# A change to a kernel

A Trainium2 kernel in Tile for eight cores. Each change is traced through the code before it is run; then its result is given, and at the end why.

## The inputs

From the reference program:

~~~python
D_MODEL = 1024
BATCH = 1
SEQ = 1024
DEPTH = 1
N_Q_HEADS = 8
N_KV_HEADS = 2
HEAD_DIM = 64
Q_GROUP = N_Q_HEADS // N_KV_HEADS
ATTN_WIDTH = N_Q_HEADS * HEAD_DIM
KV_WIDTH = N_KV_HEADS * HEAD_DIM
WINDOW = 128
BLOCK = 128
N_BUCKETS = 32
MAX_DISTANCE = 128
NEG_INF = -1e30
SSM_WIDTH = D_MODEL // 2
SSM_GROUP = 16
SSM_GROUPS = SSM_WIDTH // SSM_GROUP
SSM_STATE = 64
DT_MIN = 1e-3
DT_MAX = 1e-1
N_BRANCHES = 2
D_FF = 4 * D_MODEL
IN_WIDTH = ATTN_WIDTH + 2 * KV_WIDTH + SSM_WIDTH + N_BRANCHES * D_MODEL
SPLITS = (ATTN_WIDTH, ATTN_WIDTH + KV_WIDTH, ATTN_WIDTH + 2 * KV_WIDTH,
          ATTN_WIDTH + 2 * KV_WIDTH + SSM_WIDTH, ATTN_WIDTH + 2 * KV_WIDTH + SSM_WIDTH + D_MODEL)
RMS_EPS = 1e-6
kernel_name = "hybrid_swa_sink_s5_gated_block"
_drawn_inputs = setup_float32
def setup_float32(seed: int = 0) -> dict:
    key = jax.random.key(0)
    ks = jax.random.split(key, 24)
    f32 = jnp.float32
    nrm = lambda k, shape, scale: jax.random.normal(k, shape, f32) * scale
    n_idx = jnp.arange(SSM_STATE, dtype=f32)
    return {
        "x": jax.random.normal(ks[0], (BATCH, SEQ, D_MODEL), f32),
        "norm_mix_pre": 1.0 + nrm(ks[1], (DEPTH, D_MODEL), 0.05),
        "norm_mix_post": 1.0 + nrm(ks[2], (DEPTH, D_MODEL), 0.05),
        "norm_mlp_pre": 1.0 + nrm(ks[3], (DEPTH, D_MODEL), 0.05),
        "norm_mlp_post": 1.0 + nrm(ks[4], (DEPTH, D_MODEL), 0.05),
        "w_in": nrm(ks[5], (DEPTH, D_MODEL, IN_WIDTH), D_MODEL ** -0.5),
        "rel_bias": nrm(ks[6], (N_BUCKETS, N_Q_HEADS), 0.5),
        "sinks": nrm(ks[7], (DEPTH, N_Q_HEADS), 0.5),
        "lam_re": -0.5 + nrm(ks[8], (DEPTH, SSM_GROUPS, SSM_STATE), 0.02),
        "lam_im": math.pi * n_idx + nrm(ks[9], (DEPTH, SSM_GROUPS, SSM_STATE), 0.02),
        "log_dt": jax.random.uniform(ks[10], (DEPTH, SSM_GROUPS), f32,
                                     math.log(DT_MIN), math.log(DT_MAX)),
        "b_re": nrm(ks[11], (DEPTH, SSM_GROUPS, SSM_STATE, SSM_GROUP), SSM_GROUP ** -0.5),
        "b_im": nrm(ks[12], (DEPTH, SSM_GROUPS, SSM_STATE, SSM_GROUP), SSM_GROUP ** -0.5),
        "c_re": nrm(ks[13], (DEPTH, SSM_GROUPS, SSM_GROUP, SSM_STATE), SSM_STATE ** -0.5),
        "c_im": nrm(ks[14], (DEPTH, SSM_GROUPS, SSM_GROUP, SSM_STATE), SSM_STATE ** -0.5),
        "d_skip": nrm(ks[15], (DEPTH, SSM_WIDTH), 1.0),
        "w_glu": nrm(ks[16], (DEPTH, SSM_WIDTH, SSM_WIDTH), SSM_WIDTH ** -0.5),
        "w_attn_branch": nrm(ks[17], (DEPTH, ATTN_WIDTH, D_MODEL), ATTN_WIDTH ** -0.5),
        "w_ssm_branch": nrm(ks[18], (DEPTH, SSM_WIDTH, D_MODEL), SSM_WIDTH ** -0.5),
        "w_out": nrm(ks[19], (DEPTH, D_MODEL, D_MODEL), D_MODEL ** -0.5),
        "w_ff_in": nrm(ks[20], (DEPTH, D_MODEL, D_FF), D_MODEL ** -0.5),
        "w_ff_out": nrm(ks[21], (DEPTH, D_FF, D_MODEL), D_FF ** -0.5),
    }
def setup_float32(seed=0):
    import zlib
    import numpy as np
    out = dict(_drawn_inputs(seed))
    spreads = {}
    factors = {'sinks': 23.348, 'lam_re': 64.0, 'b_re': 2.729, 'b_im': 2.8, 'c_re': 2.741, 'c_im': 2.772}
    for name, (base, spread) in spreads.items():
        noise = np.random.default_rng([zlib.crc32(name.encode()), seed]).standard_normal(out[name].shape)
        drawn = base * np.exp(spread * noise) if base else spread * noise
        out[name] = __import__('jax').numpy.asarray(drawn.astype(out[name].dtype))
    for name, factor in factors.items():
        out[name] = (out[name] * factor).astype(out[name].dtype)
    return out
def setup_inputs():
    return {k: jnp.asarray(v).astype(jnp.bfloat16) for k, v in setup_float32(0).items()}
~~~

## The kernel

This version passes the check below.

~~~python
import math
import numpy as np
import concourse.bass as bass
from concourse import mybir
from concourse.kernels.custom_comms import mesh
F32 = mybir.dt.float32
BF = mybir.dt.bfloat16
ACT = mybir.ActivationFunctionType
ALU = mybir.AluOpType
AX = mybir.AxisListType
GROUPS = [list(range(8))]
ALL = ("core_a", "core_b", "hbm")
EPS = 1e-6
NA = 34
NJ = NA + 2
NK = NJ + 128
MAGIC = 12582912.0
TAGS = {
    "oall0": "wu", "oall1": "wq", "fb": "wg0",
    "wo0": "cw1_w0", "wo1": "cw1_w1", "wo2": "cv1_w0", "wo3": "cv1_w1",
    "cv2_w0": "cv1_w0", "cv2_w1": "cv1_w1", "cw2_w0": "cw1_w0", "cw2_w1": "cw1_w1",
    "ang": "wf1", "rnd": "wf2", "o2": "bias", "trig": "wf1b",
    "x1b": "wb", "h2": "gs", "ob": "wa", "tg2": "x_halo", "zT": "x_halo", "x1t": "pr",
    "fa0": "ma", "fa1": "x_halo",
}
H2A, FT, FR = ("wu", "wq"), ("wu", "wq"), ("wab", "wsb")
def input_shard_spec():
    return {
        "w_ff_in": (None, None, ALL), "w_ff_out": (None, ALL, None),
    }
def _bf16(a):
    import ml_dtypes
    return np.asarray(a, np.float32).astype(ml_dtypes.bfloat16)
def _consts():
    ident = np.eye(128, dtype=np.float32)
    zg = np.zeros((128, 4, 240), np.float32)
    for g in range(4):
        for c in range(16):
            zg[16 * g + c, g, 112 + c] = 1.0
    zt = np.zeros((128, 8, 112), np.float32)
    for t in range(8):
        for c in range(16):
            zt[16 * t + c, t, 48 + c] = 1.0
    m = np.zeros(NK, np.float32)
    off = np.zeros((128, NK), np.float32)
    m[0:8] = m[8:16] = np.arange(7, -1, -1)
    m[16:25] = m[25:34] = np.arange(9)
    m[NA:NA + 2] = 1
    m[NJ:] = 8 * np.arange(128)
    for half, (a1, a2, q1, q2) in enumerate(((.25, .5, .25, .5), (0., .25, .5, .75))):
        r = slice(64 * half, 64 * half + 64)
        off[r, 0:8] = a1
        off[r, 8:16] = a2
        off[r, 16:25] = q1
        off[r, 25:34] = q2
        off[r, NA] = .25
    mo = np.stack([np.broadcast_to(m, (128, NK)), off], 1)
    d = 255 - np.arange(384)
    dd = np.maximum(d, 1).astype(np.float32)
    big = 16 + (np.log(dd / np.float32(16)) / np.float32(math.log(8)) * np.float32(16)).astype(np.int32)
    big = np.minimum(big, 31)
    bk = np.where(np.maximum(d, 0) < 16, np.maximum(d, 0), big)
    oh = np.zeros((33, 384), np.float32)
    ok = (d >= 0) & (d < 128)
    oh[bk[ok], np.nonzero(ok)[0]] = 1.0
    oh[32, ~ok] = -1e30
    selc = np.zeros((8, 128, 48), np.float32)
    for s in range(8):
        for g in range(4):
            for a in range(3):
                selc[s, 32 * a + 8 * g + s, 4 * a + g] = 1.0
        for k in range(16):
            selc[s, 96 + k, 12 + k] = 1.0
            selc[s, 16 * s + k, 32 + k] = 1.0
        selc[s, :, 28] = -1e30 if s == 0 else 0.0
    zsel = np.zeros((128, 240), np.float32)
    for r in range(8):
        for t in range(16):
            zsel[16 * r + t, 112 + t] = 1.0
    return ident, zg, zt, mo, oh, selc, zsel
def kernel(tc, ins, outs):
    nc = tc.nc
    ident_n, zg_n, zt_n, mo_n, oh_n, selc_n, zsel_n = _consts()
    ident_d = nc.inline_tensor(_bf16(ident_n), "c_ident")
    flip_d = nc.inline_tensor(_bf16(ident_n[::-1].copy()), "c_flip")
    zg_d = nc.inline_tensor(_bf16(zg_n.reshape(128, -1)), "c_zg")
    zt_d = nc.inline_tensor(_bf16(zt_n.reshape(128, -1)), "c_zt")
    mo_d = nc.inline_tensor(_bf16(mo_n.reshape(128, -1)), "c_mo")
    oh_d = nc.inline_tensor(_bf16(oh_n), "c_oh")
    selc_d = nc.inline_tensor(_bf16(selc_n), "c_selc")
    zsel_d = nc.inline_tensor(_bf16(zsel_n), "c_zsel")
    vec_d = nc.dram_tensor("bias_vec", [8, 384], BF)
    pid = nc.partition_id()
    SYNC = mybir.DependencyInfo(mybir.DependencyClass.Sync, mybir.DependencyReason.DATA)
    import contextlib
    with contextlib.ExitStack() as st:
        cp = st.enter_context(tc.sbuf_pool(name="cp", bufs=1))
        early = contextlib.ExitStack()
        ps_m = early.enter_context(tc.psum_pool(name="ps_m", bufs=8))
        def bank(name, dt=F32, pool=None):
            return (pool or ps_m).tile([128, 512 if dt == F32 else 1024], dt, name=name, tag="ps")
        def T(shape, dt, name):
            return cp.tile(shape, dt, name=name, tag=TAGS.get(name, name))
        def half(tags, name):
            r = []
            for i, tg in enumerate(tags):
                t = cp.tile([128, 2, 2, 8, 128], BF, name=f"{name}{i}", tag=TAGS.get(tg, tg))
                r += [t[:, 0], t[:, 1]]
            return r
        V, G, S, P = nc.vector, nc.gpsimd, nc.scalar, nc.tensor
        ET = mybir.EngineType
        st.enter_context(tc.manual_schedule(engines={ET.PE, ET.DVE, ET.Activation, ET.SP, ET.Pool}))
        x2 = ins["x"][0]
        x_own = T([128, 1024], BF, "x_own")
        x_halo = T([128, 1024], BF, "x_halo")
        ident = T([128, 128], BF, "ident")
        selc = T([128, 48], BF, "selc")
        pt_in = T([96, 128], BF, "pt_in")
        g_in = T([16, 128], BF, "g_in")
        ldt = T([128, 4], BF, "ldt")
        def mine(n, pat, **kw):
            return ins[n][0].rearrange(pat, s=8, **kw)[bass.ds(pid, 1)].squeeze(0)
        nc.sync.dma_start(out=x_own[:], in_=x2[bass.ds(pid * 128, 128), :])
        nc.scalar.dma_start(out=ident[:], in_=ident_d[:, :])
        nc.scalar.dma_start(out=pt_in[0:32, :].rearrange("g (a p) -> g a p", a=2),
                            in_=ins["lam_re"][0].unsqueeze(1).to_broadcast([32, 2, 64]))
        nc.scalar.dma_start(out=pt_in[32:64, :].rearrange("g (a p) -> g a p", a=2),
                            in_=ins["lam_im"][0].unsqueeze(1).to_broadcast([32, 2, 64]))
        for i, n in enumerate(("norm_mix_pre", "norm_mlp_pre")):
            nc.gpsimd.dma_start(out=g_in[8 * i:8 * i + 8, :], in_=ins[n][0].rearrange("(k p) -> k p", p=128))
        nc.gpsimd.dma_start(out=pt_in[64:96, :].rearrange("g (s c) -> g s c", s=8),
                            in_=ins["d_skip"][0].rearrange("(g c) -> g c", c=16).unsqueeze(1).to_broadcast([32, 8, 16]))
        S.preload_act_table_set("natural_log_exp_and_others")
        nc.sync.dma_start(out=selc[:], in_=selc_d[bass.ds(pid, 1)].squeeze(0))
        nc.sync.dma_start(out=ldt[:], in_=mine("log_dt", "(g s) -> s g").partition_broadcast(128))
        wu = T([128, 8, 512], BF, "wu")
        wkv = T([128, 8, 256], BF, "wkv")
        wq = T([128, 8, 512], BF, "wq")
        wg = [T([128, 8, 512], BF, f"wg{i}") for i in range(2)]
        wgB = T([128, 2, 8, 512], BF, "wgB")
        wg += [wgB[:, 0], wgB[:, 1]]
        wglu = T([128, 4, 512], BF, "wglu")
        wab = T([128, 4, 1024], BF, "wab")
        wsb = T([128, 4, 1024], BF, "wsb")
        win = ins["w_in"][0]
        chain = []
        def wload(out, in_):
            i = nc.sync.dma_start(out=out, in_=in_)
            if len(chain) >= 4:
                tc.add_manual_dep(i.ins, chain[-4].name, SYNC, reason="order of loads")
            chain.append(i.ins)
        def wcols(out, src, c0, n, parts):
            for a in range(parts):
                k = 8 // parts
                wload(out[:, a * k:(a + 1) * k, :],
                      src[a * k * 128:(a + 1) * k * 128, c0:c0 + n].rearrange("(k p) c -> p k c", p=128))
        mo = T([128, 2, NK], BF, "mo")
        bt = [T([128, 4, 16], BF, f"bt{i}") for i in range(2)]
        call = T([128, 2, 4, 64], BF, "call")
        relb = T([33, 8], BF, "relb")
        oh = T([33, 384], BF, "oh")
        def wcol(out, src, c0, n, a, parts):
            k = 8 // parts
            wload(out[:, a * k:(a + 1) * k, :],
                  src[a * k * 128:(a + 1) * k * 128, c0:c0 + n].rearrange("(k p) c -> p k c", p=128))
        def load_b(t, n, h):
            nc.sync.dma_start(out=t[64 * h:64 * h + 64], in_=mine(n, "(g s) p c -> s p g c"))
        def load_c(i, n):
            nc.sync.dma_start(out=call[:, i], in_=ins[n][0].rearrange("g c p -> (g c) p").rearrange("(j q) p -> q j p", q=128))
        sk = T([128, 8], BF, "sk")
        flip = T([128, 128], BF, "flip")
        wcol(wu, win, 768, 512, 0, 4)
        wcol(wu, win, 768, 512, 1, 4)
        nc.sync.dma_start(out=mo[:].rearrange("p a j -> p (a j)"), in_=mo_d[:, :])
        wcol(wu, win, 768, 512, 2, 4)
        load_b(bt[0], "b_re", 0)
        wcol(wu, win, 768, 512, 3, 4)
        load_b(bt[0], "b_re", 1)
        wload(x_halo[:], x2[bass.ds(((pid + 7) % 8) * 128, 128), :])
        load_b(bt[1], "b_im", 0)
        load_c(0, "c_re")
        load_b(bt[1], "b_im", 1)
        wcol(wkv, win, 512, 256, 0, 2)
        load_c(1, "c_im")
        nc.sync.dma_start(out=relb[0:32, :], in_=ins["rel_bias"][:, :])
        wcol(wkv, win, 512, 256, 1, 2)
        nc.sync.dma_start(out=oh[:], in_=oh_d[:, :])
        wcol(wq, win, 0, 512, 0, 4)
        nc.sync.dma_start(out=sk[:], in_=ins["sinks"][0].partition_broadcast(128))
        wcol(wq, win, 0, 512, 1, 4)
        nc.sync.dma_start(out=flip[:], in_=flip_d[:, :])
        wcol(wq, win, 0, 512, 2, 4)
        def tt(eng, out, a, b, op):
            return eng.tensor_tensor(out, a, b, op)
        fl = lambda a: a.rearrange("p g k -> p (g k)")
        epst = T([128, 1], F32, "epst")
        mhalf = T([128, 1], F32, "mhalf")
        lnhalf = T([128, 1], F32, "lnhalf")
        ones = T([128, 128], F32, "ones")
        wz = T([128, 512], BF, "wz")
        V.memset(wz[:], 0.0)
        def warm(n):
            wmp = bank("wmp")
            for _ in range(n):
                P.matmul(wmp[:], wz[:, 0:128], wz[:], start=True, stop=True)
        warm(9)
        zg = T([64, 4, 240], BF, "zg")
        zt = T([128, 8, 112], BF, "zt")
        G.memset(zg[:], 0.0)
        G.memset(zt[:], 0.0)
        G.tensor_copy(zg[:, :, 112:128], ident[0:64, 0:64].rearrange("p (g c) -> p g c", g=4))
        G.tensor_copy(zt[:, :, 48:64], ident[:].rearrange("p (t c) -> p t c", t=8))
        V.memset(epst[:], EPS)
        V.memset(ones[:], 1.0)
        V.memset(lnhalf[:], math.log(0.5))
        V.memset(relb[32:33, :], 1.0)
        V.memset(mhalf[:], -0.5)
        Bpad = T([128, 4, 15, 16], BF, "Bpad")
        Epad = T([128, 4, 16, 16], BF, "Epad")
        Rt = T([128, 4, 128], F32, "Rt")
        gc = T([128, 4, 128], BF, "gc")
        gg = T([128, 4, 128], BF, "gg")
        for ap in (Bpad[:], Epad[:, :, 0:7, :], Rt[:, :, 0:1], gc[:, :, 0:1], gg[:, :, 0:1]):
            V.memset(ap, 0.0)
        junk = T([128, 1024], BF, "junk")
        dt = T([128, 4], F32, "dt")
        ss = T([128, 1], F32, "rs_ss")
        rs = T([128, 1], F32, "rs")
        gtp = bank("gtp")
        P.matmul(gtp[:, 0:16], g_in[:], ident[0:16, 0:16], start=True, stop=True)
        gpre = T([128, 16], F32, "gpre")
        V.tensor_copy(gpre[:], gtp[:, 0:16])
        gmix, gmlp = gpre[:, 0:8], gpre[:, 8:16]
        S.activation(junk[:], x_own[:], ACT.Square, accum_out=ss[:])
        S.activation(dt[:], ldt[:], ACT.Exp)
        S.activation(rs[:], ss[:], ACT.Ln, bias=epst[:], scale=1.0 / 1024)
        S.activation(rs[:], rs[:], ACT.Exp, scale=-0.5)
        hT = T([128, 8, 128], BF, "hT")
        tp = bank("hT_tp", BF)
        for k in range(8):
            P.transpose(tp[:, 128 * k:128 * k + 128], x_own[:, 128 * k:128 * k + 128], ident[:])
        for q in range(2):
            tt(V, hT[:, 4 * q:4 * q + 4, :], tp[:, 512 * q:512 * q + 512].rearrange("p (k t) -> p k t", k=4),
               gmix[:, 4 * q:4 * q + 4].unsqueeze(2).to_broadcast([128, 4, 128]), ALU.mult)
        ptp = bank("ptp")
        P.matmul(ptp[:, 0:12], pt_in[:], selc[0:96, 0:12], start=True, stop=True)
        pt = T([128, 12], F32, "pt")
        V.tensor_copy(pt[:], ptp[:, 0:12])
        lr, li, dcol = pt[:, 0:4], pt[:, 4:8], pt[:, 8:12]
        warm(5)
        lrdt = T([128, 4], F32, "lrdt")
        phi = T([128, 4], F32, "phi")
        tw = T([128, 4], F32, "tw")
        drs = T([128, 128], F32, "drs")
        V.tensor_scalar(drs[:], ident[:], rs[:], None, ALU.mult)
        tt(V, phi[:], li, dt[:], ALU.mult)
        tt(V, lrdt[:], lr, dt[:], ALU.mult)
        V.tensor_scalar(phi[:], phi[:], 1.0 / (2 * math.pi), None, ALU.mult)
        marg = T([128, 4, NA], F32, "marg")
        tt(V, marg[:], mo[:, 0, 0:NA].unsqueeze(1).to_broadcast([128, 4, NA]),
           lrdt[:].unsqueeze(2).to_broadcast([128, 4, NA]), ALU.mult)
        V.tensor_scalar(tw[:], phi[:], MAGIC, MAGIC, ALU.add, ALU.subtract)
        rbp = bank("rbp")
        P.matmul(rbp[:, 0:128], ones[:], drs[:], start=True, stop=True)
        rsb = T([128, 128], F32, "rsb")
        V.tensor_copy(rsb[:], rbp[:, 0:128])
        mag = T([128, 4, NA], F32, "mag")
        S.activation(mag[:], marg[:], ACT.Exp)
        S.preload_act_table(ACT.Sin)
        tt(V, phi[:], phi[:], tw[:], ALU.subtract)
        trig = T([128, 4, NJ], F32, "trig")
        CS = T([128, 2, 4, 128], F32, "CS")
        ang = T([128, 4, NK], F32, "ang")
        rnd = T([128, 4, NK], F32, "rnd")
        Ct, St = CS[:, 0], CS[:, 1]
        TWO_PI = 2 * math.pi * (1 - 1e-6)
        for g in range(4):
            V.scalar_tensor_tensor(ang[:, g, 0:NJ], mo[:, 0, 0:NJ], phi[:, g:g + 1], mo[:, 1, 0:NJ], ALU.mult, ALU.add)
        V.tensor_scalar(rnd[:, :, 0:NJ], ang[:, :, 0:NJ], MAGIC, MAGIC, ALU.add, ALU.subtract)
        tt(V, ang[:, :, 0:NJ], ang[:, :, 0:NJ], rnd[:, :, 0:NJ], ALU.subtract)
        S.activation(trig[:], ang[:, :, 0:NJ], ACT.Sin, scale=TWO_PI)
        up = [bank(f"up{g}") for g in range(4)]
        for k in range(8):
            for g in range(4):
                P.matmul(up[g][:, 0:128], wu[:, k, 128 * g:128 * g + 128], hT[:, k, :], start=(k == 0), stop=(k == 7))
        sm = T([128, 12, 4], F32, "sm")
        ar, ai, den, t0, t1, fr, fi, nr = [sm[:, i, :] for i in range(8)]
        tt(V, t0, lr, lr, ALU.mult)
        tt(V, t1, li, li, ALU.mult)
        tt(V, den, t0, t1, ALU.add)
        V.reciprocal(den, den)
        a8, r8 = ang[:, :, NJ:NK], rnd[:, :, NJ:NK]
        for g in range(4):
            G.tensor_scalar(a8[:, g], mo[:, 0, NJ:NK], phi[:, g:g + 1], None, ALU.mult)
        u_own = T([128, 4, 8, 16], BF, "u_own")
        for g in range(4):
            tt(V, u_own[:, g], up[g][:, 0:128].rearrange("p (k s) -> p s k", s=8),
               rsb[:].rearrange("p (k s) -> p s k", s=8), ALU.mult)
        uT = T([64, 8, 128], BF, "uT")
        mesh.tile_mesh_alltoall_device(tc, uT[:], u_own[:].rearrange("p g s k -> p g (s k)"), "R (S c) g t -> S (g c) R t",
                                       sizes=dict(c=16), replica_groups=GROUPS)
        G.tensor_scalar(r8, a8, MAGIC, MAGIC, ALU.add, ALU.subtract)
        tt(G, a8, a8, r8, ALU.subtract)
        warm(4)
        ctp = bank("ctp")
        for i in range(2):
            for j in range(4):
                for h in range(2):
                    P.matmul(ctp[64 * h:64 * h + 64, 64 * i + 16 * j:64 * i + 16 * j + 16], call[:, i, j, :], selc[:, 32:48], start=True, stop=True)
        cT = T([128, 2, 4, 16], F32, "cT")
        S.copy(cT[:].rearrange("p a g c -> p (a g c)"), ctp[:, 0:128])
        pw = T([128, 4, NA], F32, "pw")
        tt(V, pw[:], trig[:, :, 0:NA], mag[:], ALU.mult)
        vp_ = bank("biasvec")
        P.matmul(vp_[0:8, 0:384], relb[:], oh[:], start=True, stop=True)
        bvec = T([8, 384], BF, "bvec")
        S.copy(bvec[:], vp_[0:8, 0:384])
        bias = T([128, 8, 256], BF, "bias")
        wcol(wq, win, 0, 512, 3, 4)
        wcol(wg[0], win, 1280, 512, 0, 4)
        wcol(wg[0], win, 1280, 512, 1, 4)
        nc.sync.dma_start(out=vec_d[:, :], in_=bvec[:])
        wcol(wg[0], win, 1280, 512, 2, 4)
        wcol(wg[0], win, 1280, 512, 3, 4)
        for a in range(2):
            wload(wab[64 * a:64 * a + 64], ins["w_attn_branch"][0][256 * a:256 * a + 256].rearrange("(j d) c -> d j c", d=64))
        nc.sync.dma_start(out=bias[:], in_=bass.AP(vec_d, 0, [[1, 128], [384, 8], [1, 256]]))
        wload(wglu[:], ins["w_glu"][0].rearrange("(k p) o -> p k o", p=128))
        wcols(wg[1], win, 1280 + 512, 512, 4)
        for a in range(4):
            wload(wsb[:, a, :], ins["w_ssm_branch"][0][128 * a:128 * a + 128])
        wcols(wg[2], win, 1280 + 1024, 512, 4)
        wcols(wg[3], win, 1280 + 1536, 512, 4)
        m1 = mag[:, :, 6]
        tt(V, ar, m1, trig[:, :, NA], ALU.mult)
        tt(V, ai, m1, trig[:, :, NA + 1], ALU.mult)
        V.tensor_scalar(nr, ar, -1.0, None, ALU.add)
        tt(V, fi, ai, lr, ALU.mult)
        tt(V, t1, ai, li, ALU.mult)
        tt(V, t0, nr, lr, ALU.mult)
        tt(V, ar, nr, li, ALU.mult)
        tt(V, fr, t0, t1, ALU.add)
        tt(V, fi, fi, ar, ALU.subtract)
        tt(V, fr, fr, den, ALU.mult)
        tt(V, fi, fi, den, ALU.mult)
        A1, A2, Q1, Q2 = pw[:, :, 0:8], pw[:, :, 8:16], pw[:, :, 16:25], pw[:, :, 25:34]
        F1 = T([128, 4, 8], F32, "F1")
        F2 = T([128, 4, 8], F32, "F2")
        ft = T([128, 2, 4, 8], F32, "ft")
        b8 = lambda a: a.unsqueeze(2).to_broadcast([128, 4, 8])
        tt(V, F1[:], A1, b8(fr), ALU.mult)
        tt(V, ft[:, 0], A2, b8(fi), ALU.mult)
        tt(V, F2[:], A2, b8(fr), ALU.mult)
        tt(V, ft[:, 1], A1, b8(fi), ALU.mult)
        tt(V, F1[:], F1[:], ft[:, 0], ALU.add)
        tt(V, F2[:], F2[:], ft[:, 1], ALU.subtract)
        def cmul(eng, out, X1, Y1, X2, Y2, op, n, name):
            bx = lambda a: a.unsqueeze(3).to_broadcast([128, 4, n, 16])
            by = lambda a: a.unsqueeze(2).to_broadcast([128, 4, n, 16])
            w0 = T([128, 4, n, 16], F32, name + "_w0")
            w1 = T([128, 4, n, 16], F32, name + "_w1")
            tt(eng, w0[:], bx(X1), by(Y1), ALU.mult)
            tt(eng, w1[:], bx(X2), by(Y2), ALU.mult)
            tt(eng, out, w0[:], w1[:], op)
        BR, BI = bt[0][:], bt[1][:]
        V1 = T([128, 4, 8, 16], BF, "V1")
        V2 = T([128, 4, 8, 16], BF, "V2")
        W2 = T([128, 4, 8, 16], BF, "W2")
        cmul(G, Epad[:, :, 7:16, :], Q1, cT[:, 0], Q2, cT[:, 1], ALU.add, 9, "cw1")
        G.tensor_copy(Rt[:, :, 1:128], mag[:, :, 24:25].to_broadcast([128, 4, 127]))
        cmul(G, W2[:], Q2[:, :, 1:9], cT[:, 0], Q1[:, :, 1:9], cT[:, 1], ALU.subtract, 8, "cw2")
        cmul(V, V1[:], F1[:], BR, F2[:], BI, ALU.add, 8, "cv1")
        V.tensor_copy(Bpad[:, :, 7, :], V1[:, :, 7, :])
        rs8 = T([128, 1], F32, "rs8")
        V.tensor_scalar(rs8[:], rs[:], 0.125, None, ALU.mult)
        hTh = T([128, 8, 128], BF, "hTh")
        tph = bank("hTh_tp", BF)
        for k in range(8):
            P.transpose(tph[:, 128 * k:128 * k + 128], x_halo[:, 128 * k:128 * k + 128], ident[:])
        warm(4)
        kv = [T([128, 256], BF, f"kv{i}") for i in range(2)]
        def keys(i, h, r):
            kp = bank(f"kp{i}")
            for k in range(8):
                P.matmul(kp[:, 0:256], h[:, k, :], wkv[:, k, :], start=(k == 0), stop=(k == 7))
            S.activation(kv[i][:], kp[:, 0:256], ACT.Copy, scale=r[:])
        S.activation(Ct, a8, ACT.Sin, scale=TWO_PI / 2)
        S.activation(Ct, Ct, ACT.Square)
        S.activation(St, a8, ACT.Sin, scale=TWO_PI)
        Up = bank("Up")
        for g in range(4):
            if g == 2:
                warm(2)
            for s in range(8):
                P.matmul(Up[:, 128 * g:128 * g + 128], zg[0:64, g, 112 - 16 * s:240 - 16 * s], uT[:, :, 16 * s:16 * s + 16],
                         start=(s == 0), stop=(s == 7))
        U = T([128, 4, 128], BF, "U")
        S.copy(fl(U[:]), Up[:])
        vp = bank("vp", BF)
        Vt = []
        def vtrans(i, v):
            for g in range(4):
                P.transpose(vp[:, 512 * i + 128 * g:512 * i + 128 * g + 128], v[:, g].rearrange("p s c -> p (s c)"), ident[:])
            vt = T([128, 4, 128], BF, f"Vt{i}")
            S.copy(fl(vt[:]), vp[:, 512 * i:512 * i + 512])
            Vt.append(vt)
        def vmul(i):
            vv = bank(f"v{i}p")
            for g in range(4):
                P.matmul(vv[:, 128 * g:128 * g + 128], Vt[i][:, g, :], U[:, g, :], start=True, stop=True)
            return vv
        vtrans(0, V1)
        cmul(V, V2[:], F1[:], BI, F2[:], BR, ALU.subtract, 8, "cv2")
        V.tensor_scalar(Ct, Ct, -2.0, 1.0, ALU.mult, ALU.add)
        keys(1, hT, rs)
        vtrans(1, V2)
        dg = T([128, 4, 128], BF, "dg")
        for g in range(4):
            V.tensor_scalar(dg[:, g, :], ident[:], dcol[:, g:g + 1], None, ALU.mult)
        hTs = T([128, 8, 128], BF, "hTs")
        V.scalar_tensor_tensor(hTs[:], hT[:], 0.5, rsb[:].unsqueeze(1).to_broadcast([128, 8, 128]), ALU.mult, ALU.mult)
        v1p = vmul(0)
        v2p = vmul(1)
        S.preload_act_table(ACT.Gelu_apprx_tanh)
        tz = bank("tz")
        Mt = T([128, 4, 128], BF, "Mt")
        for g in range(4):
            o = tz[:, 128 * g:128 * g + 128]
            P.matmul(o, dg[:, g, :], ident[:], start=True, stop=False)
            for s in range(8):
                P.matmul(o, Bpad[:, g, 7 - s:15 - s, :].rearrange("p s c -> p (s c)"),
                         Epad[:, g, 7 - s:15 - s, :].rearrange("p s c -> p (s c)"), start=False, stop=(s == 7))
        rsh_ss = T([128, 1], F32, "rsh_ss")
        rsh_v = T([128, 1], F32, "rsh_v")
        rsh = T([128, 1], F32, "rsh")
        for k in range(8):
            S.activation(hTh[:, k, :], tph[:, 128 * k:128 * k + 128], ACT.Copy, scale=gmix[:, k:k + 1])
        S.copy(fl(Mt[:]), tz[:])
        S.activation(junk[:], x_halo[:], ACT.Square, accum_out=rsh_ss[:])
        r3 = lambda a: a.rearrange("p (g k) -> p g k", g=4)
        wa = T([128, 4, 128], F32, "wa")
        wb = T([128, 4, 128], F32, "wb")
        tt(V, wa[:], r3(v1p[:]), Ct, ALU.mult)
        tt(V, wb[:], r3(v2p[:]), St, ALU.mult)
        tt(V, wa[:], wa[:], wb[:], ALU.add)
        gs = T([128, 4, 128], F32, "gs")
        V.tensor_tensor_scan(fl(gs[:]), fl(Rt[:]), fl(wa[:]), 0.0, ALU.mult, ALU.add)
        tt(V, gc[:, :, 1:128], gs[:, :, 0:127], Ct[:, :, 0:127], ALU.mult)
        tt(V, gg[:, :, 1:128], gs[:, :, 0:127], St[:, :, 0:127], ALU.mult)
        V.tensor_scalar(rsh_v[:], rsh_ss[:], 1.0 / 1024, EPS, ALU.mult, ALU.add)
        G.tensor_tensor(rsh[:], rsh_v[:], mhalf[:], ALU.pow)
        V.tensor_scalar(bias[:, :, 0:128], bias[:, :, 0:128], selc[:, 28:29], None, ALU.add)
        qp = bank("qp")
        for k in range(8):
            P.matmul(qp[:], hT[:, k, :], wq[:, k, :], start=(k == 0), stop=(k == 7))
        warm(1)
        yp = bank("yp")
        z = T([128, 4, 128], BF, "z")
        keys_h = lambda: keys(0, hTh, rsh)
        for g in range(4):
            o = yp[:, 128 * g:128 * g + 128]
            P.matmul(o, Mt[:, g, :], U[:, g, :], start=True, stop=False)
            P.matmul(o, Epad[:, g, 8:16, :].rearrange("p s c -> p (s c)"), gc[:, g, :], start=False, stop=False)
            P.matmul(o, W2[:, g].rearrange("p s c -> p (s c)"), gg[:, g, :], start=False, stop=True)
        S.activation(fl(z[:]), yp[:], ACT.Gelu_apprx_tanh)
        q_sb = T([128, 4, 2, 64], BF, "q_sb")
        S.activation(q_sb[:], qp[:].rearrange("p (a j d) -> p j a d", a=2, j=4), ACT.Copy, scale=rs8[:])
        keys_h()
        zp = [bank("zp0"), bank("zp1")]
        zT = T([64, 1024], BF, "zT")
        zTv = zT[:].rearrange("p (k t) -> p t k", t=8)
        for q in range(2):
            for t in range(4 * q, 4 * q + 4):
                for g in range(4):
                    P.matmul(zp[q][0:64, 128 * (t % 4):128 * (t % 4) + 128], zt[:, t, 48 - 16 * g:112 - 16 * g], z[:, g, :],
                             start=(g == 0), stop=(g == 3))
        V.tensor_copy(zTv[:, 0:4, :], zp[0][0:64, :].rearrange("p (t k) -> p t k", t=4))
        V.tensor_copy(zTv[:, 4:8, :], zp[1][0:64, :].rearrange("p (t k) -> p t k", t=4))
        zr = T([128, 4, 128], BF, "zr")
        mesh.tile_mesh_alltoall_device(tc, zr[:], zT[:], "R (g c) (S t) -> S (R c) g t", sizes=dict(g=4, c=16, t=128),
                                       replica_groups=GROUPS)
        qkp = bank("qkp", BF)
        for i in range(2):
            P.transpose(qkp[:, 512 + 128 * i:640 + 128 * i], kv[i][:, 0:128], ident[:])
        for j in range(4):
            P.transpose(qkp[:, 128 * j:128 * j + 128], q_sb[:, j].rearrange("p a d -> p (a d)"), ident[:])
        qkT = T([128, 6, 128], BF, "qkT")
        S.copy(qkT[:].rearrange("p j t -> p (j t)"), qkp[:, 0:768])
        S.preload_act_table(ACT.Exp)
        sinks = T([128, 8], F32, "sinks")
        V.tensor_copy(sinks[:], sk[:])
        mx = T([128, 8], F32, "mx")
        nm = T([128, 8], F32, "nm")
        sums = T([128, 8], F32, "sums")
        gt = T([128, 4, 512], BF, "gt")
        def gate(i):
            gp = bank(f"gp{i}")
            for m in range(4):
                for k in range(8):
                    P.matmul(gp[:, 128 * m:128 * m + 128], wg[i][:, k, 128 * m:128 * m + 128], hTs[:, k, :], start=(k == 0), stop=(k == 7))
            return gp
        def gate_t(i, gp):
            S.activation(gt[:, i, :], gp[:], ACT.Tanh)
        pr = T([128, 4, 2, 256], BF, "pr")
        for n in range(4):
            b = bank(f"sp{n}")
            a = n // 2
            for i in range(2):
                j = 2 * (n % 2) + i
                o = b[:, 256 * i:256 * i + 256]
                P.matmul(o, flip[:], bias[:, 2 * n + i, :], start=True, stop=False)
                P.matmul(o, qkT[64 * a:64 * a + 64, j, :], qkT[64 * a:64 * a + 64, 4:6, :].rearrange("p i t -> p (i t)"),
                         start=False, stop=True)
            V.tensor_reduce(mx[:, 2 * n:2 * n + 2], b[:].rearrange("p (a k) -> p a k", a=2), AX.X, ALU.max)
            c = slice(2 * n, 2 * n + 2)
            tt(V, mx[:, c], mx[:, c], sinks[:, c], ALU.max)
            V.tensor_scalar(nm[:, c], mx[:, c], -1.0, None, ALU.mult)
            for h in (2 * n, 2 * n + 1):
                S.activation(pr[:, h % 4, h // 4, :], b[:, 256 * (h % 2):256 * (h % 2) + 256], ACT.Exp, bias=nm[:, h:h + 1], accum_out=sums[:, h:h + 1])
        es = T([128, 8], F32, "es")
        tt(V, es[:], sinks[:], nm[:], ALU.add)
        S.activation(es[:], es[:], ACT.Exp)
        gp0 = gate(0)
        tt(V, sums[:], sums[:], es[:], ALU.add)
        V.reciprocal(sums[:], sums[:])
        for a in range(2):
            for j in range(4):
                h = j + 4 * a
                V.tensor_scalar(pr[:, j, a, :], pr[:, j, a, :], sums[:, h:h + 1], None, ALU.mult)
        gate_t(0, gp0)
        glp = bank("glp")
        for m in range(4):
            for k in range(4):
                P.matmul(glp[:, 128 * m:128 * m + 128], wglu[:, k, 128 * m:128 * m + 128], zr[:, k, :], start=(k == 0), stop=(k == 3))
        tg = T([128, 4, 128], BF, "tg")
        S.activation(fl(tg[:]), glp[:], ACT.Tanh, scale=0.5)
        prT = T([128, 2, 2, 4, 128], BF, "prT")
        for i in range(2):
            pp = bank(f"pp{i}", BF)
            for a in range(2):
                for j in range(4):
                    n = a * 4 + j
                    P.transpose(pp[:, 128 * n:128 * n + 128], pr[:, j, a, 128 * i:128 * i + 128], ident[:])
            (S.copy if i else V.tensor_copy)(prT[:, i].rearrange("p a j t -> p (a j t)"), pp[:])
        gp1 = gate(1)
        op = bank("op")
        for a in range(2):
            for i in range(2):
                P.matmul(op[64 * a:64 * a + 64, :], kv[i][:, 128 + 64 * a:192 + 64 * a], prT[:, i, a].rearrange("p j t -> p (j t)"),
                         start=(i == 0), stop=(i == 1))
        z2 = T([128, 4, 128], BF, "z2")
        V.scalar_tensor_tensor(fl(z2[:]), fl(tg[:]), 1.0, fl(zr[:]), ALU.add, ALU.mult)
        aT = T([128, 4, 128], BF, "aT")
        V.tensor_copy(fl(aT[:]), op[:])
        gate_t(1, gp1)
        ma = T([128, 2, 512], BF, "ma")
        mg = T([128, 2, 512], BF, "mg")
        tg2 = T([128, 2, 512], BF, "tg2")
        ysp = []
        for n in range(2):
            yb = bank(f"ys{n}")
            for m in range(4):
                c = 512 * n + 128 * m
                for g in range(4):
                    P.matmul(yb[:, 128 * m:128 * m + 128], wsb[:, g, c:c + 128], z2[:, g, :], start=(g == 0), stop=(g == 3))
            ysp.append(yb)
        for n in range(2):
            yb = bank(f"ya{n}")
            for m in range(4):
                c = 512 * n + 128 * m
                for j in range(4):
                    P.matmul(yb[:, 128 * m:128 * m + 128], wab[:, j, c:c + 128], aT[:, j, :], start=(j == 0), stop=(j == 3))
            V.scalar_tensor_tensor(ma[:, n, :], gt[:, n, :], 1.0, yb[:], ALU.add, ALU.mult)
        for n in range(2):
            gate_t(2 + n, gate(2 + n))
            V.tensor_scalar(tg2[:, n, :], gt[:, 2 + n, :], 0.5, 0.5, ALU.mult, ALU.add)
            tt(V, mg[:, n, :], tg2[:, n, :], ysp[n][:], ALU.mult)
            tt(V, mg[:, n, :], mg[:, n, :], ma[:, n, :], ALU.add)
        S.preload_act_table_set("natural_log_exp_and_others")
        gpost = T([128, 1024], BF, "gpost")
        gq = T([128, 256], BF, "gq")
        zsel = T([128, 240], BF, "zsel")
        wo = [T([128, 2, 1024], BF, f"wo{i}") for i in range(4)]
        wf1 = T([128, 8, 512], BF, "wf1")
        wf2 = T([128, 4, 1024], BF, "wf2")
        for a in range(4):
            wload(wo[a][:], ins["w_out"][0][256 * a:256 * a + 256].rearrange("(k p) c -> p k c", p=128))
        wload(gpost[:], ins["norm_mix_post"][0].partition_broadcast(128))
        wload(zsel[:], zsel_d[:, :])
        wcols(wf1, ins["w_ff_in"][0], 0, 512, 4)
        for a in range(4):
            wload(wf2[:, a, :], ins["w_ff_out"][0][128 * a:128 * a + 128])
        for q in range(4):
            nc.sync.dma_start(out=gq[32 * q:32 * q + 32, :], in_=ins["norm_mlp_post"][0][256 * q:256 * q + 256].partition_broadcast(32))
        mT = mg[:].rearrange("p n (m t) -> p (n m) t", t=128)
        s2 = T([128, 2], F32, "s2")
        wop = [bank("wop0"), bank("wop1")]
        def wout(n, k):
            P.matmul(wop[n][:], mT[:, k, :], wo[k // 2][:, k % 2, 512 * n:512 * n + 512], start=(k == 0), stop=(k == 7))
        for n in range(2):
            for k in range(4):
                wout(n, k)
        for n in range(2):
            for k in range(4, 8):
                wout(n, k)
            S.activation(junk[:, 0:512], wop[n][:], ACT.Square, accum_out=s2[:, n:n + 1])
        s2s = T([128, 1], F32, "s2s")
        tt(V, s2s[:], s2[:, 0:1], s2[:, 1:2], ALU.add)
        roh = T([128, 1], F32, "roh")
        S.activation(roh[:], s2s[:], ACT.Ln, bias=epst[:], scale=0.25 / 1024)
        S.activation(roh[:], roh[:], ACT.Exp, bias=lnhalf[:], scale=-0.5)
        warm(8)
        x1 = T([128, 1024], BF, "x1b")
        x1t = T([128, 1024], BF, "x1t")
        ss3 = T([128, 2], F32, "ss3")
        x1p = bank("x1p", BF)
        h2 = T([128, 8, 128], BF, "h2")
        for n in range(2):
            c = slice(512 * n, 512 * n + 512)
            V.scalar_tensor_tensor(x1t[:, c], wop[n][:], roh[:], gpost[:, c], ALU.mult, ALU.mult)
            tt(V, x1[:, c], x1t[:, c], x_own[:, c], ALU.add)
            for k in range(4 * n, 4 * n + 4):
                P.transpose(x1p[:, 128 * k:128 * k + 128], x1[:, 128 * k:128 * k + 128], ident[:])
        for q in range(4):
            o, i_ = h2[:, 2 * q:2 * q + 2, :].rearrange("p k t -> p (k t)"), x1p[:, 256 * q:256 * q + 256]
            if q < 3:
                S.copy(o, i_)
            else:
                V.tensor_copy(o, i_)
        x1q = T([128, 4, 256], BF, "x1q")
        for h in range(2):
            xqp = bank(f"xqp{h}")
            for pi in (2 * h, 2 * h + 1):
                for q in range(4):
                    P.matmul(xqp[32 * q:32 * q + 32, 256 * (pi % 2):256 * (pi % 2) + 256], ident[:, 32 * pi:32 * pi + 32],
                             x1[:, 256 * q:256 * q + 256], start=True, stop=True)
            S.copy(x1q[:, 2 * h:2 * h + 2, :].rearrange("p a c -> p (a c)"), xqp[:])
        gs1 = T([128, 32], F32, "gs1")
        gsum = T([128, 128], F32, "gsum")
        vals = T([128, 4, 2], F32, "vals")
        V.memset(vals[:], 0.0)
        V.tensor_reduce(gs1[:], ident[:].rearrange("p (q t) -> p t q", q=4), AX.X, ALU.add)
        V.tensor_copy(gsum[:].rearrange("p (q t) -> p q t", q=4), gs1[:].unsqueeze(1).to_broadcast([128, 4, 32]))
        for k in range(8):
            V.tensor_scalar(wf1[:, k, :], wf1[:, k, :], gmlp[:, k:k + 1], None, ALU.mult)
        for n in range(2):
            c = slice(512 * n, 512 * n + 512)
            S.activation(junk[:, c], x1[:, c], ACT.Square, accum_out=ss3[:, n:n + 1])
        ss3s = T([128, 1], F32, "ss3s")
        tt(V, ss3s[:], ss3[:, 0:1], ss3[:, 1:2], ALU.add)
        lnsq = T([128, 1], F32, "lnsq")
        sq = T([128, 1], F32, "sq")
        S.activation(lnsq[:], ss3s[:], ACT.Ln, bias=epst[:], scale=1.0 / 1024)
        S.activation(sq[:], lnsq[:], ACT.Exp, scale=-1.0)
        for pi in range(4):
            r = slice(32 * pi, 32 * pi + 32)
            V.tensor_scalar(vals[r, pi, 0:1], lnsq[r], -1.0, None, ALU.mult)
            V.tensor_scalar(vals[r, pi, 1:2], sq[r], sq[r], 1.0 / 1024, ALU.mult, ALU.mult)
        h2a = half(H2A, "h2a")
        warm(8)
        with tc.collective(replica_groups=GROUPS, shared_outs=h2a, sems=4) as cc:
            for i in range(4):
                inc = cc.remote_dma_broadcast_einops(h2a[i], h2[:, 2 * i:2 * i + 2, :], remote_sem=cc.sems[i], repeat="R p a t -> S p a R t")
                cc.wait_inc(cc.sems[i], inc, acquire=[h2a[i]])
        early.close()
        fb = T([128, 4, 8, 8, 16], BF, "fb")
        with tc.psum_pool(name="ps_f", bufs=8, reuse_waits="tile") as pf:
            fps = [[bank(f"f{m}{n}", F32, pf) for n in range(2)] for m in range(4)]
            def ff1(k, m, n):
                P.matmul(fps[m][n][:], wf1[:, k, 128 * m:128 * m + 128],
                         h2a[k // 2][:, k % 2, 4 * n:4 * n + 4, :].rearrange("p r t -> p (r t)"), start=(k == 0), stop=(k == 7))
            for k in range(6):
                for m in range(4):
                    for n in range(2):
                        ff1(k, m, n)
            for m in range(4):
                for n in range(2):
                    ff1(6, m, n)
                    ff1(7, m, n)
                    fa = T([128, 512], BF, f"fa{n}")
                    S.activation(fa[:], fps[m][n][:], ACT.Relu)
                    fv = fa[:].rearrange("p (s b t) -> p s b t", s=4, b=8)
                    tt(V, fb[:, m, :, 4 * n:4 * n + 4, :].rearrange("p b s t -> p s b t"), fv, fv, ALU.mult)
        ps_o = st.enter_context(tc.psum_pool(name="ps_o", bufs=4, reuse_waits="tile"))
        ps_e = st.enter_context(tc.psum_pool(name="ps_e", bufs=4, reuse_waits="tile"))
        fT = half(FT, "fT")
        fr_ = half(FR, "fr")
        v2 = lambda a: a.rearrange("p a r t -> p (a r t)")
        fT = [v2(a)[:, 1024 * i:1024 * i + 1024] for a in fT for i in range(2)]
        fr_ = [v2(a)[:, 1024 * i:1024 * i + 1024] for a in fr_ for i in range(2)]
        ov = outs[0][0].rearrange("(r x t) (q c) -> x q t r c", r=8, x=4, q=4)
        outp = cp.tile([128, 4, 8, 256], BF, name="outp", tag="wgB")
        s4 = T([128, 4], F32, "s4")
        r4 = T([128, 4], F32, "r4")
        o2 = T([128, 4, 256], F32, "o2")
        ob = T([128, 4, 256], BF, "ob")
        fin = {}
        def ffn2(b, mid=None):
            for n in range(2):
                o = bank(f"o{b}{n}", F32, ps_o)
                for m in range(4):
                    P.matmul(o[:], fb[:, m, b].rearrange("p s t -> p (s t)"), wf2[:, m, 512 * n:512 * n + 512], start=(m == 0), stop=(m == 3))
                c = slice(512 * n, 512 * n + 512)
                if n == 0:
                    V.tensor_copy(fT[b][:, c], o[:])
                    if mid:
                        mid()
                else:
                    S.copy(fT[b][:, c], o[:])
            inc = cc.remote_dma_broadcast_einops(fr_[b], fT[b], remote_sem=cc.sems[b], rearrange="R (S p) f -> S (R p) f", sizes=dict(p=16))
            cc.wait_inc(cc.sems[b], inc, acquire=[fr_[b]])
        def fold(pi):
            f = bank(f"fin{pi}", F32, ps_e)
            for q in range(4):
                for i in range(2):
                    P.matmul(f[32 * q:32 * q + 32, 0:256], zsel[:, 112 - 16 * i:144 - 16 * i],
                             fr_[2 * pi + i][:, 256 * q:256 * q + 256], start=(i == 0), stop=(i == 1))
            S.activation(junk[:, 0:256], f[:, 0:256], ACT.Square, accum_out=s4[:, pi:pi + 1])
            fin[pi] = f
        def total(pi):
            t = bank(f"tot{pi}", F32, ps_e)
            P.matmul(t[:, 0:1], gsum[:], s4[:, pi:pi + 1], start=True, stop=True)
            c = r4[:, pi:pi + 1]
            S.activation(c, t[:, 0:1], ACT.Ln, bias=epst[:], scale=vq[:, pi, 1:2])
            S.activation(c, c, ACT.Exp, bias=vq[:, pi, 0:1], scale=-0.5)
            V.scalar_tensor_tensor(o2[:, pi, :], fin[pi][:, 0:256], c, gq[:], ALU.mult, ALU.mult)
            tt(V, ob[:, pi, :], o2[:, pi, :], x1q[:, pi, :], ALU.add)
        def gather(pi):
            inc = cc.remote_dma_broadcast_einops(outp[:, pi], ob[:, pi, :], remote_sem=cc.sems[8 + pi], repeat="R p f -> S p R f")
            cc.wait_inc(cc.sems[8 + pi], inc, acquire=[outp[:, pi]])
            for q in range(4):
                nc.sync.dma_start(out=ov[pi, q], in_=outp[32 * q:32 * q + 32, pi])
        vlp = bank("vlp", F32, ps_e)
        P.matmul(vlp[:, 0:8], gsum[:], vals[:].rearrange("p a b -> p (a b)"), start=True, stop=True)
        vq = T([128, 4, 2], F32, "vq")
        V.tensor_copy(vq[:].rearrange("p a b -> p (a b)"), vlp[:, 0:8])
        with tc.collective(replica_groups=GROUPS, shared_outs=[*fr_, outp[:]], sems=12) as cc:
            for b in range(4):
                ffn2(b)
            fold(0)
            ffn2(4, lambda: total(0))
            gather(0)
            ffn2(5)
            fold(1)
            ffn2(6, lambda: total(1))
            gather(1)
            ffn2(7)
            fold(2)
            total(2)
            gather(2)
            fold(3)
            total(3)
            gather(3)
~~~

## The check

Each version is built for the chip and then run in the instruction-level simulator with its race detector on. The run must end, and the outputs must be finite and agree with the reference within bounds. A version can fail by a data race, a semaphore race, a deadlock, NaN or inf, wrong values, a read of memory that it has not written, or a refusal by the build. The simulator fills memory that was never written with NaN and refuses most reads of bytes that still belong to an earlier tile. Tile gives a tile its slot at its first write; tiles of one tag take their slots in the order in which the code first writes them, while other ready work may be reordered; a deadlock over slots is found when the kernel is built. The race detector takes semaphore waits and drains, with what follows from them, as order. Queue order serves between TensorE's matmuls and transposes, except in the row-tile case below; on another engine it does not order a compute instruction's write after an earlier compute instruction's read, whatever the distance. It also counts as data races, when nothing orders them, two engines on one PSUM bank and 32-partition quadrant, reads included; two matmuls from different row tiles of one tiling mode into one bank and quadrant; and two Pool instructions in which different Q7 cores both read or both write the same 16 partitions, the cores being counted from each operand's start partition. A wait on an engine's compute instruction covers its earlier compute instructions. Most reads of SBUF or PSUM bytes last written under another tensor's name are refused, padding included.

## Change 1, to the kernel above

~~~diff
--- before.py
+++ after.py
@@ -3,6 +3,7 @@
 import concourse.bass as bass
 from concourse import mybir
 from concourse.kernels.custom_comms import mesh
+from concourse import libnrt
 F32 = mybir.dt.float32
 BF = mybir.dt.bfloat16
 ACT = mybir.ActivationFunctionType
@@ -695,6 +696,8 @@
         o2 = T([128, 4, 256], F32, "o2")
         ob = T([128, 4, 256], BF, "ob")
         fin = {}
+        arms = [libnrt.ArmIdentity(k, n=libnrt.TRN2_NUM_CORES_PER_NODE) for k in range(libnrt.TRN2_NUM_CORES_PER_NODE)]
+        place = {a.logical: a.pa for a in arms}
         def ffn2(b, mid=None):
             for n in range(2):
                 o = bank(f"o{b}{n}", F32, ps_o)
@@ -726,8 +729,15 @@
             V.scalar_tensor_tensor(o2[:, pi, :], fin[pi][:, 0:256], c, gq[:], ALU.mult, ALU.mult)
             tt(V, ob[:, pi, :], o2[:, pi, :], x1q[:, pi, :], ALU.add)
         def gather(pi):
-            inc = cc.remote_dma_broadcast_einops(outp[:, pi], ob[:, pi, :], remote_sem=cc.sems[8 + pi], repeat="R p f -> S p R f")
-            cc.wait_inc(cc.sems[8 + pi], inc, acquire=[outp[:, pi]])
+            sem = cc.sems[8 + pi]
+            for arm in tc.SwitchCoreId([ET.Pool], n=libnrt.TRN2_NUM_CORES_PER_NODE):
+                rank = arm.logical % 8
+                home = place[arm.logical - rank]
+                cc.remote_dma(outp[:, pi, rank, :], ob[:, pi, :], remote_sem=sem, pid=home.pnc, routing_id=home.rid,
+                              dma_engine_mask=libnrt.get_dma_mask_from_physical(arm.pa.phys, home.phys))
+                if rank == 0:
+                    cc.wait_inc(sem, sum(bin(libnrt.get_dma_mask_from_physical(place[arm.logical + r].phys, home.phys)).count("1")
+                                         for r in range(8)), acquire=[outp[:, pi]])
             for q in range(4):
                 nc.sync.dma_start(out=ov[pi, q], in_=outp[32 * q:32 * q + 32, pi])
         vlp = bank("vlp", F32, ps_e)
~~~

### Trace

1. The diff, hunk by hunk.
 - Import: adds `libnrt`. No memory is touched.
 - Before `ffn2`: builds `arms` and `place`, Python tables from logical core to physical address. No device instruction.
 - `gather(pi)`: the broadcast into `outp[:, pi]` and its unconditional `cc.wait_inc` are removed. In their place comes a `tc.SwitchCoreId([ET.Pool], ...)` with one `cc.remote_dma` per arm, into `outp[:, pi, rank, :]` on `home`, and a `cc.wait_inc` only under `if rank == 0`. Semaphores are `cc.sems[8 + pi]`, 8 to 11. The tag is `wgB`, through `outp`. The four `nc.sync.dma_start(out=ov[pi, q], ...)` lines are unchanged and sit outside the switch.

2. The tables. `place = {a.logical: a.pa for a in arms}` has a key for each `k` in the node, if `logical` covers the same range. In an arm, `rank = arm.logical % 8` and `home = place[arm.logical - rank]`. Logical 0 gives rank 0, home 0. Logical 5 gives rank 5, home 0. Logical 127, the last if a node has 16 chips of 8 cores, gives rank 7, home 120. For the group of eight that runs, every arm names the same home: the group's rank 0. In the wait, `place[arm.logical + r]` with r from 0 to 7 is evaluated only where `arm.logical` is a multiple of 8, so 120 + 7 = 127 stays in the table. No key is missing.

3. Shapes. `ob[:, pi, :]` is [128, 256] BF. `outp` is `[128, 4, 8, 256]`, so `outp[:, pi, rank, :]` is [128, 256] BF. Source and destination match, without a cast, SBUF to SBUF. The first trip (pi 0, rank 0) covers elements 0..255 of a partition's row; a middle one (pi 2, rank 3) starts at 2*2048 + 3*256 = 4864; the last (pi 3, rank 7) at 6144 + 1792 = 7936 and ends at 8191, inside the 8192 elements. Eight senders write eight disjoint slices, so they cannot overwrite one another.

4. Where the slices land, compared with before. The old line used `repeat="R p f -> S p R f"` with a broadcast: each sender R placed its block at index R in the `outp` of every receiver S. The new line places it at index `rank` in the `outp` of `home` only. Over one `pi`, the home core receives eight blocks. Cores of rank 1 to 7 receive none: none of the arms names their `pid` and `routing_id` as a destination.

5. Question: is the home's count right? The wait sums the bits of the DMA masks of the eight senders, each computed with the same arguments (sender phys, home phys) as its `dma_engine_mask`. If each engine in the mask posts one increment, the sum equals the total. How `cc.remote_dma` increments is not in the printed lines, so this stays open, but both sides use one formula. Each `pi` has its own semaphore, 8 to 11, and the `ffn2` transfers use 0 to 7, so one gather's increments cannot fill another's wait. The Trainium skill's DMA page says that only a semaphore's full count means that all data landed, and the home waits for the sum over all eight.

6. Question: on the home, are the stores ordered after the wait? `acquire=[outp[:, pi]]` inside the rank-0 arm marks the tile as produced on Pool, and the SP stores read `outp[32 * q:32 * q + 32, pi]`. Tile adds a dependency from the switch's Pool block to the SP reads. On the home the wait is within that block. This holds for pi 0 through 3.

7. Question: what do the same stores read on rank 1? There the Pool block executes only the send. `if rank == 0` is false while its arm is built, so the arm has no wait, and step 4 found no sender to that core. The next lines run on all cores: `for q in range(4): nc.sync.dma_start(out=ov[pi, q], in_=outp[32 * q:32 * q + 32, pi])`. They read 32 partitions by 8 by 256 elements of `outp`.

8. Question: does something else write `outp` on rank 1? The printed uses of `outp` are its declaration, `shared_outs=[*fr_, outp[:]]`, the remote send, the acquire and the store. There is no memset, copy or local DMA into it. The send writes the home's copy, not the local one. Naming it in `shared_outs` announces a destination and moves no bytes.

9. What lies in those bytes? `outp` carries `tag="wgB"` in the pool `cp` with `bufs=1`. The earlier tile `wgB = T([128, 2, 8, 512], BF, "wgB")` takes 2*8*512*2 = 16384 bytes per partition; `outp` takes 4*8*256*2 = 16384. The same slot is fully covered. `wgB` was filled by `wcols(wg[2], ...)` and `wcols(wg[3], ...)` and read by `gate(2)` and `gate(3)`. On rank 1 the bytes read by the store for pi 0, the first 4096 of each partition, hold gate weights under the name `wgB`. The check refuses most reads of bytes last written under another tensor's name.

10. Question: could the stores of ranks 1 to 7 be skipped or harmless? They are under no condition on the core, and DRAM contents downstream do not matter to a refused read. Even if it were let through, `ov` on those cores would receive gate weights in place of the result, since in the original every core stored all eight blocks. That would be wrong values at the comparison if those cores' outputs are compared.

11. Remaining places. `ob` has separate slices per `pi`, and `gather(pi)` follows `total(pi)`, whose `tt(V, ob[:, pi, :], ...)` writes the source; Tile orders the Pool send after it. A race of the unordered store with a remote write exists on no core: on the home the acquire orders it, elsewhere there is no write. A hang of ranks 1 to 7 is not shown, since they lost only a wait. Whether the builder accepts a wait in some arms only, with manual scheduling, is not decided by the printed lines.

12. Weighing. The unwritten read on seven of eight cores is certain on every schedule and comes with the stores of `gather(0)`, before any output comparison. A refusal by the builder is possible but no printed line shows one; wrong values would be met only later. The forecast is a refused read of `outp` bytes that still hold `wgB` data on a core other than rank 0.

Verdict before the run: it reads memory that it has not written, or goes out of bounds (chance of passing: 4 in 100).

### Result

The version read memory that it had not written, or went out of bounds.

~~~text
concourse.bass_interp.WorkerFailure: Worker process crashed during simulation: 2 (exit code 1), 3 (exit code 1), 4 (exit code 1), 5 (exit code 1), 6 (exit code 1), 7 (exit code 1), 8 (exit code 1)
Worker 2 raised RuntimeError: Attempt to read data for sbuf tensor outp_1276 (id: 154) accessed memory that's potentially conflicting with
- wgB_131 (line 104, id: 18)
(The other workers' errors are in this exception's `raised`, and on stderr.)
~~~

## Why change 1 failed

Another version passed the same check. Against the failing version:

~~~diff
--- before.py
+++ after.py
@@ -730,7 +730,7 @@
             tt(V, ob[:, pi, :], o2[:, pi, :], x1q[:, pi, :], ALU.add)
         def gather(pi):
             sem = cc.sems[8 + pi]
-            for arm in tc.SwitchCoreId([ET.Pool], n=libnrt.TRN2_NUM_CORES_PER_NODE):
+            for arm in tc.SwitchCoreId([ET.Pool, ET.SP], n=libnrt.TRN2_NUM_CORES_PER_NODE):
                 rank = arm.logical % 8
                 home = place[arm.logical - rank]
                 cc.remote_dma(outp[:, pi, rank, :], ob[:, pi, :], remote_sem=sem, pid=home.pnc, routing_id=home.rid,
@@ -738,8 +738,8 @@
                 if rank == 0:
                     cc.wait_inc(sem, sum(bin(libnrt.get_dma_mask_from_physical(place[arm.logical + r].phys, home.phys)).count("1")
                                          for r in range(8)), acquire=[outp[:, pi]])
-            for q in range(4):
-                nc.sync.dma_start(out=ov[pi, q], in_=outp[32 * q:32 * q + 32, pi])
+                    for q in range(4):
+                        nc.sync.dma_start(out=ov[pi, q], in_=outp[32 * q:32 * q + 32, pi])
         vlp = bank("vlp", F32, ps_e)
         P.matmul(vlp[:, 0:8], gsum[:], vals[:].rearrange("p a b -> p (a b)"), start=True, stop=True)
         vq = T([128, 4, 2], F32, "vq")
~~~

In the failing version each arm of `tc.SwitchCoreId([ET.Pool], ...)` sends its `ob[:, pi, :]` to one destination, `home = place[arm.logical - rank]`, the group's rank 0. Ranks 1 to 7 receive nothing into `outp`. Yet the stores `nc.sync.dma_start(out=ov[pi, q], in_=outp[32 * q:32 * q + 32, pi])` stand after the join and run on every core.

`outp` has `tag="wgB"` in `cp` with `bufs=1`; both tiles take 16384 bytes per partition. On a rank that receives nothing, the stored bytes are still the gate weights written under `wgB`. The message names that pair, `outp_1276` against `wgB_131`, and workers 2 to 8 crash while worker 1 is absent from the list: seven of eight cores, likely the ranks 1 to 7. The deciding rule, that bytes last written under another tensor's name may as a rule not be read, is the check's.

The repair moves the store loop under `if rank == 0` and adds `ET.SP` to the switch, so only the core that receives the eight blocks stores them. That cures the read. In the kernel before change 1 the broadcast with `repeat="R p f -> S p R f"` filled every core's `outp`.

By the code, the failing version on a chip would write gate weights to `ov` on seven cores (not run); whether those copies count as output there is not printed.

The trace in hindsight. The forecast was right. Steps 4, 7 and 9 decided it: no sender to ranks 1 to 7, unconditional stores, and the shared `wgB` slot, recounted at 16384 bytes each. The message confirms all three, with seven workers failing.

Step 6 is false in "On the home the wait is within that block": `cc.wait_inc` executes nothing by default; the later reads of `outp` wait, and after the join they wait for the largest total over the arms, on every core. So step 7's "the arm has no wait" misses that the join pads the other arms up to that total; this count brings no data. Step 11's "they lost only a wait" falls with it: the stores of ranks 1 to 7 still wait for the padded count, and what these cores lost is the data.

Step 5 left the engines' increments open as unprinted. The passing version has the same sends and the same sum, and it ended; a Tile kernel waits at its end for every announced count, so the home's total is reached. Step 11's doubt about a wait in some arms only is settled: the build accepted it.

To carry over. When a broadcast to all cores becomes a send to one, check every later read of the destination buffer on the cores that no longer receive, and which earlier tile of the same tag still fills those bytes.
